# A change to a kernel

A Trainium2 kernel in raw Bass. Each change is traced through the code before it is run; then its result is given, and at the end why.

## The inputs

From the reference program:

~~~python
D_MODEL = 1024
BATCH = 1
SEQ = 512
DEPTH = 1
D_MIX = 2 * D_MODEL
D_CONV = D_MIX // 2
D_LRU = D_MIX - D_CONV
CONV_GROUPS = 8
LRU_HEADS = 8
LRU_HEAD_DIM = D_LRU // LRU_HEADS
CONV_KERNEL = 31
SHORT_CONV = 4
LRU_C = 8.0
D_IN = 3 * D_CONV + 2 * D_LRU
EPS = 1e-6
N_META = 16
GRID_W = 64
Q_BLOCK = 128
ROPE_THETA = 10000.0
MLA_HEADS = 4
Q_LORA = 256
KV_LORA = 128
NOPE_DIM = 128
ROPE_DIM = 64
V_DIM = 128
QK_DIM = NOPE_DIM + ROPE_DIM
GQA_HEADS = 4
GQA_KV_HEADS = 2
GQA_DIM = 128
AXIAL_HALF = GQA_DIM // 2
MLA_WIDTH = MLA_HEADS * V_DIM
GQA_WIDTH = GQA_HEADS * GQA_DIM
MIX_WIDTH = MLA_WIDTH + GQA_WIDTH
IN_SPLITS = (Q_LORA, KV_LORA, ROPE_DIM, GQA_HEADS * GQA_DIM, GQA_KV_HEADS * GQA_DIM, GQA_KV_HEADS * GQA_DIM)
IN_COLS = sum(IN_SPLITS)
IN_OFFSETS = tuple(int(o) for o in np.cumsum(IN_SPLITS)[:-1])
N_EXPERTS = 32
TOP_K = 4
D_FF = D_MODEL
SWIGLU_LIMIT = 7.0
SWIGLU_ALPHA = 1.702
RMS_EPS = 1e-6
LN_EPS = 1e-5
DEEPNORM_ALPHA = (2.0 * DEPTH) ** 0.25
def setup_inputs(seed=0):
    out = dict(first_inputs(seed))
    for name, value in second_inputs(seed + 1).items():
        if name != "x":
            out[name + "_2"] = value
    return out
def setup_inputs(seed=0):
    import zlib
    import numpy as np
    out = dict(_drawn_inputs(seed))
    spreads = {}
    factors = {'dw_b': 4.444,
     'cln_b': 6.888,
     'pw2_b': 3.803,
     'br': 8.0,
     'bi': 4.67,
     'g_q_a_2': 4.67,
     'g_q_gqa_2': 5.606,
     'g_k_gqa_2': 5.089,
     'b_router_2': 3.538,
     'b_gate_up_2': 8.0,
     'b_down_2': 6.41,
     'ln2_b_2': 2.853}
    for name, (base, spread) in spreads.items():
        noise = np.random.default_rng([zlib.crc32(name.encode()), seed]).standard_normal(out[name].shape)
        drawn = base * np.exp(spread * noise) if base else spread * noise
        out[name] = __import__('jax').numpy.asarray(drawn.astype(out[name].dtype))
    for name, factor in factors.items():
        out[name] = (out[name] * factor).astype(out[name].dtype)
    return out
~~~

## The kernel

This version passes the check below. Parts that the changes do not touch are left out, as marked.

~~~python
from contextlib import ExitStack
import math
import concourse.bass as bass
from concourse import mybir
F32 = mybir.dt.float32
F32R = mybir.dt.float32r
I32 = mybir.dt.int32
U32 = mybir.dt.uint32
ALU = mybir.AluOpType
ACT = mybir.ActivationFunctionType
AX = mybir.AxisListType
P = 128
D = 1024
KD = D // P
T = 512
TC = T // P
META = 16
L = T + META
LC = TC + 1
# ... lines 20 to 26 left out
HM = 4
NOPE, ROPE = 128, 64
# ... lines 29 to 76 left out
ADDED = [sum(max(x - 1, 0) for x in FIRST_TAPS[:j]) for j in range(9)]
class Steps:
    def __init__(self, eng, sem):
        self.eng, self.sem, self.n = eng, sem, 0
    def go(self, ins):
        self.n += 1
        ins.then_inc(self.sem, 1)
    def wait(self):
        self.eng.wait_ge(self.sem, self.n)
    def link(self, ins):
        self.go(ins)
        self.wait()
def program(nc, a, out, h1_dram, y_dram):
    slot_rows = nc.dram_tensor("slot_rows", (P * BLOCKS, 2), F32, kind="Internal").ap()
    slot_blocks = slot_rows.rearrange("(p b) w -> p b w", b=BLOCKS)
    with ExitStack() as ctx:
        sems = {}
        def sig(name):
            if name not in sems:
                sems[name] = ctx.enter_context(nc.semaphore(name))
            return sems[name]
        def sb(name, shape, dt=F32):
            return ctx.enter_context(nc.sbuf_tensor(name, shape, dt))
        ps = ctx.enter_context(nc.psum_tensor("ps", [P, 8, 512], F32))
# ... lines 101 to 103 left out
        qk_rows = sb("qk_rows", [P, 2 * P + E])
        small = sb("small", [P, 512])
        split = sb("split", [P, 2, SPLITS, D], F32R)
        xTs = sb("xTs", [P, 2, KD, P], F32R)
# ... lines 108 to 113 stand in the diff
        FILL_AT = ARENA - 842
        arena = sb("arena", [P, ARENA])
        slots = sb("slots", [P, 36])
        bgu = sb("bgu", [P, 2 * D], F32R)
        eo = sb("eo", [P, P], F32R)
        hTm = sb("hTm", [P, 2, KD, META], F32R)
        def ch(name, k=0, n=1):
            o = CHAN[name][0] + k
            return chan[:, o:o + n]
        def cst(name, lo=0, hi=None, p=P):
            o, n = CONST[name]
            return const[0:p, o + lo:o + (n if hi is None else hi)]
# ... lines 126 to 135 stand in the diff
                if len(shape) == 3:
                    v = v.rearrange("p (a b c) -> p a b c", b=shape[1], c=shape[2])
                return v
        m1 = Area()
# ... lines 140 to 168 left out
        flat = [x[:].rearrange("p a k n -> p (a k n)").rearrange("p (k n) -> p k n", n=T) for x in (xTs, aTs)]
        hT_hi, hT_low = halves(flat[0]) + halves(flat[1]), halves(hT_rest) + [bgu[:, q * T:(q + 1) * T] for q in range(4)]
        vc_hi = halves(Area(AT_LRU).take(KD, T, of=arena_r))
        v_tmp = Area(AT_LRU).take(KD, T)
        vc_lo = halves(Area(AT_VC).take(KD, T, of=arena_r))
        scs_lo = halves(Area(AT_V).take(KD, T, of=arena_r))
        scs_hi = hT_hi
        ylru_lo = halves(Area(AT_Y).take(KD, T, of=arena_r))
# ... lines 177 to 215 stand in the diff
        xe = m3.take(D)
        ysb = m3.take(D)
        actv = m3.take(D)
        glu = m3.take(2, T)
# ... lines 220 to 287 left out
        def rows_of(t):
            return P if t < TC else META
        BANK_QN = [4 + j for j in range(HM)]
        ONE = cst("one")
        IDENT = cst("ident")
# ... lines 293 to 303 left out
        def last_use(n):
# ... lines 305 to 314 left out
            if n == T_Q:
                return sig("qp_ps"), TC
            if n == T_KV:
                return sig("vm_ps"), LC
            return sig("w_lo"), N_SPLIT + 4 * (n - T_O + 1)
        ORDER = [TC] + list(range(TC))
        Z_UNITS = [(0, t) for t in ORDER] + [(1, t) for t in range(TC)] + [(2, t) for t in range(LC)]
        Z_WIDE = (448, 512, 512)
# ... lines 323 to 328 stand in the diff
        TURN_BANK = (0, 2, 4, 4)
        BIAS_BANK = (4, 5, 6, 2)
        loads_before = [len([n for n in range(N_PHASE1) if n % RING1 == s_]) if s_ < RING1 else 0 for s_ in range(SLOTS)]
        def both_rows(tt, e):
            ident = cst("ident")
            return tt(eo[:], ident[:, bass.ds(e, 1)].to_broadcast([P, P]), ident[:, bass.ds(e + E, 1)].to_broadcast([P, P]),
# ... lines 335 to 380 left out
        def mix_free(eng, n):
            if n == 2:
                eng.wait_ge(sig("scores_ps"), len(UNITS))
# ... lines 384 to 393 left out
        def _(sp):
# ... lines 395 to 398 left out
            def load(n, dst, src):
                if n >= RING1:
                    sp.wait_ge(*last_use(n - RING1))
                sp.dma_start(dst, src).then_inc(tile_ready[n % RING1], 16)
# ... lines 403 to 417 left out
            for n in range(N_IN2):
                g, kk = n // 2, n % 2
# ... lines 420 to 464 left out
        def _(pool):
# ... lines 466 to 491 left out
            for j in range(KD):
                for q in range(1, FIRST_TAPS[j]):
                    at = ADDED[j] + q - 1
                    pool.wait_ge(sig("tap_made"), MADE[j] + q + 1)
                    if at > 0:
                        pool.wait_ge(sig("tap_added"), at)
                    G.tensor_tensor(vc[:, j, :], vc[:, j, :], tap_out[:, at % 4, :], ALU.add).then_inc(sig("tap_added"), 1)
            pool.wait_ge(sig("slots_stored"), 16)
            pool.wait_ge(sig("u_taken"), N_IN)
            pool.dma_start(gate1[:], a["rows"][:, ROWS["gate_b"]:ROWS["gate_b"] + D].partition_broadcast(P)).then_inc(sig("gateb_in"), 16)
            pool.dma_start(x2[:], a["x"].rearrange("(t p) d -> p t d", p=P)).then_inc(sig("xtok_in"), 16)
            pool.wait_ge(sig("pw2_ready"), 2 * N_PW2)
            pool.dma_start(rows1.rearrange("p a b -> p (a b)"),
                           a["rows"][:, ROWS["final_g"]:ROWS["final_g"] + 3 * D].partition_broadcast(P)).then_inc(sig("rows1_in"), 16)
            pool.dma_start(h[0:META, TC, :], a["meta_tokens_2"][:, :]).then_inc(sig("meta_in"), 16)
            def load_rows(dst, name, n, signal):
                pool.dma_start(dst, a["rows"][:, ROWS[name]:ROWS[name] + n].partition_broadcast(P)).then_inc(signal, 16)
            pool.wait_ge(sig("h_ready"), LC)
            pool.dma_start(tab[:, 0:TC, :], a["tab"][0:T, :].rearrange("(t p) n -> p t n", p=P)).then_inc(sig("tab_in"), 16)
            pool.dma_start(tab[0:META, TC, :], a["tab"][T:L, :]).then_inc(sig("tab_in"), 16)
# ... lines 512 to 588 left out
            with pool.Fori(1, n_items) as m:
                def load_slots(dst, item, signal):
                    b = pool.value_load(bint[0:1, bass.ds(item, 1)], min_val=0, max_val=BLOCKS - 1)
                    pool.dma_start(dst.rearrange("p (o w) -> p o w", o=1), slot_blocks[:, bass.ds(b, 1), :]).then_inc(signal, 16)
# ... lines 593 to 608 left out
        def _(pe):
            mm = nc.tensor.matmul
# ... lines 611 to 630 left out
            def attention(pe):
                mm = nc.tensor.matmul
                def scores(u):
                    hh, qt = UNITS[u]
                    b = 2 * (u % 2)
                    q = slice(qt * P, (qt + 1) * P)
# ... lines 637 to 651 stand in the diff
                        pe.wait_ge(sig("probT"), 2 * u)
                    pe.wait_ge(sig("prob"), u + 1)
                    for c in range(TC):
                        i = nc.tensor.transpose(ps[:, 4, c * P:(c + 1) * P], pr[:, u % 2, c * P:(c + 1) * P], IDENT)
                    i = nc.tensor.transpose(ps[0:META, 5, 0:P], pr[:, u % 2, T:L], IDENT)
                    i.then_inc(sig("probT_ps"), 1)
                def weigh(u):
                    hh, qt = UNITS[u]
                    pe.wait_ge(sig("probT"), 2 * (u + 1))
                    if u >= 2:
                        pe.wait_ge(sig("o_taken"), u - 1)
                    for c in range(LC):
                        r = rows_of(c)
                        if hh < HM:
                            val = vm[0:r, c, hh * P:(hh + 1) * P]
                        else:
# ... lines 668 to 684 stand in the diff
                    i = nc.tensor.transpose(ps[:, TURN_BANK[t] + k // 4, (k % 4) * P:(k % 4 + 1) * P], o_tok[:, t, k * P:(k + 1) * P], IDENT)
                i.then_inc(sig("oT_ps"), 1)
            def item_index(one, bank):
                for c in range(TC):
                    i = mm(ps[:, bank, 0:2], one[:, c, :], dcur[:, c, :], start=(c == 0), stop=(c == TC - 1))
# ... lines 690 to 694 left out
            def experts(pe):
# ... lines 696 to 740 left out
                with pe.Fori(0, n_items) as i:
# ... lines 742 to 746 left out
                    def pair(p, banks, lhs, k, start, stop):
                        for n_ in range(2):
# ... lines 749 to 751 left out
                            product(c, banks, lhs, k + n_, 1, 0, False, False).then_inc(sig("hi_used"), 1)
# ... lines 753 to 800 left out
            for kk in range(KD):
                pe.wait_ge(sig("xsq"), kk + 1)
                mm(ps[:, 4, :], cst("mean"), rep[:, kk % 2, :], start=(kk == 0), stop=(kk == KD - 1)).then_inc(sig("xsq_summed"), 1)
# ... lines 804 to 824 left out
            for n in range(N_IN):
                if n >= 2:
                    pe.wait_ge(sig("u_taken"), n - 1)
                dst = [ps[:, 2 * (n % 2) + half, :] for half in range(2)]
# ... lines 829 to 899 left out
            def turn_h(i):
# ... lines 901 to 909 left out
                for k in range(KD):
                    dst = ps[:, b, k * META:(k + 1) * META] if t == TC else ps[:, b + k // 4, (k % 4) * P:(k % 4 + 1) * P]
# ... lines 912 to 914 left out
            def z_half(unit, kk):
# ... lines 916 to 925 left out
                for q in range(4):
                    k = 4 * kk + q
                    for x_, w_ in THREE:
                        i = mm(ps[0:r, Z_BANK[unit], 0:wd], hz[t][:, x_, k, :], w[w_][:, q, :],
                               start=(k == 0 and (x_, w_) == (0, 0)), stop=(k == KD - 1 and (x_, w_) == (0, 1)))
                if kk == 1:
                    i.then_inc(sig("z_ready"), 1)
                elif unit + 1 == LC:
                    i.then_inc(sig("z_used"), 1)
            def turn_a(o):
                t = ORDER[o]
# ... lines 937 to 943 stand in the diff
                    src = zA[0:r, t, j * P:(j + 1) * P] if j < 3 else kr_two[o % 2][0:r, :]
                    i = nc.tensor.transpose(ps[:, 0, j * P:j * P + r], src, cst("ident", 0, r, r))
                i.then_inc(sig("turned_ps"), 1)
# ... lines 947 to 954 stand in the diff
            turn_h(0)
            turn_h(1)
            z_half(0, 0)
# ... lines 958 to 986 left out
            pe.wait_ge(sig("turned"), LC)
            for j in range(HM):
                pe.wait_ge(sig("z"), LC + TC + j + 1)
# ... lines 990 to 996 stand in the diff
                           wq[:, k, :].rearrange("p (h n) -> p h n", h=HM)[:, :, P:192], start=(k == 0), stop=(k == 1))
                i.then_inc(sig("qp_ps"), 1)
            wait_tile(pe, T_KV)
            wkv = tile(T_KV)[:, 0:D]
            pe.wait_ge(sig("z"), 2 * LC + TC)
# ... lines 1002 to 1032 stand in the diff
            def mixed(n, t):
                if n < 2 or t == 0:
                    pe.wait_ge(sig("w_lo"), N_SPLIT + 4 * (n + 1))
                pe.wait_ge(sig("oT_lo"), 2 * (t + 1))
                half, g = n % 2, n // 2
                w = [x.rearrange("p (k n) -> p k n", k=4) for x in mix_parts(n)]
                for kk in range(4):
# ... lines 1040 to 1085 left out
        def _(act):
# ... lines 1087 to 1132 left out
            def weights_high(s):
# ... lines 1134 to 1138 left out
                A(split_parts(s)[0][:, c_], tile(ring_tile(s))[:, c_], ACT.Copy).then_inc(sig("w_hi"), 1)
# ... lines 1140 to 1147 left out
            for k in range(KD):
                act.wait_ge(sig("hT"), k + 1)
                A(hT_hi[k], hT[:, k, :], ACT.Copy).then_inc(sig("hT_hi"), 1)
            weights_high(-N_INR)
            weights_high(-N_INR + 1)
            for n in range(18):
# ... lines 1154 to 1158 left out
                if n < KD:
                    for q in range(FIRST_TAPS[n]):
# ... lines 1161 to 1164 left out
                        else:
                            at = ADDED[n] + q - 1
                            if at >= 4:
                                act.wait_ge(sig("tap_added"), at - 3)
                            A(tap_out[:, at % 4, :], src, ACT.Copy, scale=w).then_inc(sig("tap_made"), 1)
# ... lines 1170 to 1189 left out
            for k in range(KD):
                act.wait_ge(sig("v_pass"), 2 * KD + k + 1)
                A(vc_hi[k], vc[:, k, :], ACT.Copy).then_inc(sig("v_act"), 1)
            gate_sig(N_IN - 1)
            weights_high(1)
            for n in range(N_PW2):
                for m in (2 * n, 2 * n + 1):
# ... lines 1197 to 1199 left out
                    A(scs_hi[m], scs[:, m, :], ACT.Copy).then_inc(sig("parts_hi"), 1)
                weights_high(n + 2)
            split_done(act, N_PW2 - 1)
            for k in range(4):
                A(ylru_hi[k], ylru[:, k, :], ACT.Copy).then_inc(sig("parts_hi"), 1)
# ... lines 1205 to 1217 left out
            def h_out(i):
                t = ORDER[i]
                for q in range(2):
                    act.wait_ge(sig("hT2_ps"), max(2 * i + q + 1, 2))
                    A(hz[t][:, 0, 4 * q:4 * q + 4, :], turned_h(i, q), ACT.Copy).then_inc(sig("hT2"), 1)
            def z_out(unit):
# ... lines 1224 to 1227 left out
                A(z[0:r, t, :], ps[0:r, Z_BANK[unit], 0:wd], ACT.Copy).then_inc(sig("z"), 1)
# ... lines 1229 to 1234 left out
            def a_out(o):
                t = ORDER[o]
                r = rows_of(t)
                tk = slice(t * P, t * P + r)
# ... lines 1239 to 1243 left out
                A(krT[:, tk], ps[:, 0, 3 * P:3 * P + r], ACT.Copy).then_inc(sig("turned"), 1)
            def b_out(t):
                act.wait_ge(sig("turned_ps"), AT_B + t + 1)
                A(qgT[:, :, t * P:(t + 1) * P], ps[:, 1, :].rearrange("p (h n) -> p h n", h=4), ACT.Copy).then_inc(sig("turned"), 1)
            def c_out(t):
                r = rows_of(t)
                act.wait_ge(sig("turned_ps"), AT_C + t + 1)
                A(kgT[:, :, t * P:t * P + r], ps[:, 2 + t % 2, 0:256].rearrange("p (h n) -> p h n", h=2)[:, :, 0:r], ACT.Copy).then_inc(sig("turned"), 1)
            nc.scalar.preload_act_table_set("natural_log_exp_and_others")
            W_Z = N_PW2 + N_OUT
# ... lines 1254 to 1307 left out
            for j in range(HM):
                act.wait_ge(sig("qkn_ps"), j + 1)
                A(qnT[:, j, :], ps[:, BANK_QN[j], :], ACT.Copy).then_inc(sig("qkn"), 1)
            def values_out(t):
                r = rows_of(t)
                act.wait_ge(sig("vm_ps"), t + 1)
                A(vm[0:r, t, :], ps[0:r, BANK_QN[t] if t < TC else 2, :], ACT.Copy).then_inc(sig("vm"), 1)
            for t in range(LC):
                c_out(t)
                if t < HM:
                    act.wait_ge(sig("qkn_ps"), HM + t + 1)
                    A(knT[:, t, 0:T], ps[:, BANK_QN[t], :], ACT.Copy).then_inc(sig("qkn"), 1)
                if t >= 1:
                    values_out(t - 1)
            act.wait_ge(sig("qkn_ps"), 2 * HM + 1)
            A(knT[:, :, T:L], ps[:, 3, 0:HM * META].rearrange("p (h n) -> p h n", h=HM), ACT.Copy).then_inc(sig("qkn"), 1)
# ... lines 1324 to 1330 stand in the diff
                act.wait_ge(sig("nmax"), u + 1)
                if u >= 2:
                    act.wait_ge(sig("probT_ps"), u - 1)
                A(pr[:, u % 2, :].rearrange("p (a b) -> p a b", a=2), ps[:, 2 * (u % 2):2 * (u % 2) + 2, 0:HALF], ACT.Exp,
                  bias=nmaxs[:, u:u + 1], scale=scale, accum_out=psums[:, u:u + 1]).then_inc(sig("prob"), 1)
            def turned(u):
# ... lines 1337 to 1339 left out
                A(pT[:, u % 2, 0:T], ps[:, 4, :], ACT.Copy).then_inc(sig("probT"), 1)
                A(pT[0:META, u % 2, T:LC * P], ps[0:META, 5, 0:P], ACT.Copy).then_inc(sig("probT"), 1)
            def mix_high(i):
                n, kk = i // 4, i % 4
# ... lines 1344 to 1348 left out
                dst = mix_parts(n)[0]
                A(dst[:, kk * 512:(kk + 1) * 512], tile(T_O + n)[:, kk * 512:(kk + 1) * 512], ACT.Copy,
                  scale=ch("g_o", 4 * (n // 2) + kk)).then_inc(sig("w_hi"), 1)
# ... lines 1352 to 1358 left out
            def oT_high(t):
                act.wait_ge(sig("oT_ps"), t + 1)
                for q in range(2):
                    A(oT[t][:, 0, 4 * q:4 * q + 4, :], ps[:, TURN_BANK[t] + q, :].rearrange("p (k n) -> p k n", k=4), ACT.Copy).then_inc(sig("oT"), 1)
            def h1_rstd(t):
                act.wait_ge(sig("ln_var"), t + 1)
                st.link(A(ln_ln[:, t:t + 1], bn_mv[:, t, 1:2], ACT.Ln, bias=cst("eps5")))
                A(ln_rstd[:, t:t + 1], ln_ln[:, t:t + 1], ACT.Exp, scale=-0.5).then_inc(sig("ln_rstd"), 1)
            def h1_out(t):
                act.wait_ge(sig("h1T_ps"), t + 1)
                for q in range(2):
                    A(h1T[:, t % 2, 4 * q:4 * q + 4, :], ps[:, OUT_BANK[t] + q, :].rearrange("p (k n) -> p k n", k=4), ACT.Copy).then_inc(sig("h1T"), 1)
# ... lines 1371 to 1390 left out
            A(bgu[:], bgu_raw, ACT.Copy).then_inc(sig("bgu_hi"), 1)
            act.wait_ge(sig("bias_in"), 48)
            A(bdown, bdown_raw, ACT.Copy).then_inc(sig("bgu_hi"), 1)
            h1_rstd(0)
# ... lines 1395 to 1403 stand in the diff
            for t in range(TC - 1):
                gate_exp(t)
            h1_out(3)
# ... lines 1407 to 1410 left out
            A(gT, ps[:, 5, :], ACT.Copy).then_inc(sig("gT"), 1)
            def high(x, q, bank, signal):
                A(x[:, 0, 4 * q:4 * q + 4, :], ps[:, bank, :].rearrange("p (k n) -> p k n", k=4), ACT.Copy).then_inc(signal, 1)
# ... lines 1414 to 1418 left out
            def output(n):
# ... lines 1420 to 1422 left out
                A(ysb, ps[:, 4:6, :].rearrange("p a b -> p (a b)"), ACT.Copy, scale=gate_s[:]).then_inc(sig("y_ready"), 1)
            with act.Fori(0, n_items) as i:
                def split_high(lo, hi):
                    for c in range(lo, hi):
# ... lines 1427 to 1432 left out
                        A(split[:, 0, c % SPLITS, :], chunk(c), ACT.Copy).then_inc(sig("hi_ready"), 1)
# ... lines 1434 to 1465 left out
        def _(dve):
# ... lines 1467 to 1501 left out
            def one_tap(j, bank):
# ... lines 1503 to 1508 left out
                dst = ps[:, 4 + j % 4, :] if in_bank[j] else vc[:, j, :]
# ... lines 1510 to 1534 left out
            def weights_low(s):
                dve.wait_ge(sig("w_hi"), split_count(s))
                split_free(dve, s)
                c_ = slice(0, split_wide(s))
                hi, lo = split_parts(s)
                V.tensor_tensor(lo[:, c_], tile(ring_tile(s))[:, c_], hi[:, c_], ALU.subtract).then_inc(sig("w_lo"), 1)
            def lru_vec(j):
                r, ig, s, al = (lru[:, q, :] for q in range(4))
                dve.wait_ge(sig("logs"), j + 1)
                V.tensor_tensor(r, r, s, ALU.subtract).then_inc(sig("logd"), 1)
# ... lines 1545 to 1554 left out
            for k in range(KD):
                dve.wait_ge(sig("hT_hi"), k + 1)
                V.tensor_tensor(hT_low[k], hT[:, k, :], hT_hi[k], ALU.subtract).then_inc(sig("hT_low"), 1)
# ... lines 1558 to 1562 left out
            for n in range(N_IN):
# ... lines 1564 to 1572 left out
                elif n < 16:
# ... lines 1574 to 1578 left out
                    x_ = xs[:, j % 2, :]
                    at = 0
                    for q in range(1, STAPS):
                        if q >= 2:
                            conv_taps(1)
                            dve.wait_ge(sig("dve_step"), at)
                        i = V.scalar_tensor_tensor(x_, lxb[:, j % 2, q:q + T], ch("sc_w", j * STAPS + q), x_, ALU.mult, ALU.add)
                        if q < STAPS - 1:
                            st.go(i)
                            at = st.n
# ... lines 1589 to 1594 left out
                else:
# ... lines 1596 to 1602 left out
                    if n == 19:
                        dve.wait_ge(sig("mod_cols"), 2)
                        for k in range(KD):
                            V.tensor_tensor(vc[:, k, :], vc[:, k, :], ps[:, 4, :], ALU.subtract).then_inc(sig("v_pass"), 1)
# ... lines 1607 to 1614 left out
                        for k in range(KD):
                            dve.wait_ge(sig("v_act"), 2 * KD + k + 1)
                            V.tensor_tensor(vc_lo[k], vc[:, k, :], vc_hi[k], ALU.subtract).then_inc(sig("v_pass"), 1)
# ... lines 1618 to 1624 left out
            for k in range(4, KD):
                dve.wait_ge(sig("parts_hi"), k - 3)
                V.tensor_tensor(ylru_lo[k], ylru[:, k, :], ylru_hi[k], ALU.subtract).then_inc(sig("parts"), 1)
# ... lines 1628 to 1632 left out
            for n in range(N_PW2):
# ... lines 1634 to 1636 left out
                for m in (2 * n, 2 * n + 1):
                    dve.wait_ge(sig("parts_hi"), 4 + m + 1)
                    V.tensor_tensor(scs_lo[m], scs[:, m, :], scs_hi[m], ALU.subtract).then_inc(sig("parts"), 1)
                weights_low(n + 2)
            for k in range(4):
                dve.wait_ge(sig("parts_hi"), 4 + KD + k + 1)
                V.tensor_tensor(ylru_lo[k], ylru[:, k, :], ylru_hi[k], ALU.subtract).then_inc(sig("parts"), 1)
# ... lines 1644 to 1678 left out
            def norm_apply(i):
                t = ORDER[i]
                r = rows_of(t)
                st.link(V.scalar_tensor_tensor(h[0:r, t, :], h[0:r, t, :], bn_mv[0:r, t, 0:1], rows1[0:r, 1, :], ALU.subtract, ALU.mult))
                dve.wait_ge(sig("emb_rstd"), i + 1)
                V.scalar_tensor_tensor(h[0:r, t, :], h[0:r, t, :], emb_rstd[0:r, t:t + 1], rows1[0:r, 2, :], ALU.mult, ALU.add).then_inc(sig("h_ready"), 1)
            def h_low(i):
                t = ORDER[i]
                for q in range(2):
                    dve.wait_ge(sig("hT2"), max(2 * i + q + 1, 2))
# ... lines 1689 to 1695 stand in the diff
            weights_low(W_Z)
            norm_stats(0)
            norm_apply(1)
# ... lines 1699 to 1701 left out
            weights_low(W_Z + 1)
# ... lines 1703 to 1709 left out
            def z_sums(unit):
                g, t = Z_UNITS[unit]
                r = rows_of(t)
                z, n_, at = ((zA, 3, 0), (zB, 4, 3), (zC, 2, 7))[g]
# ... lines 1714 to 1725 left out
            rope = rtmp[:, 0, :]
            rope2 = rtmp[:, 1, :]
            def rotate(dst1, dst2, x1, x2_, cos, sin, t1, t2, signal=None):
                st.go(V.tensor_tensor(t1, x1, cos, ALU.mult))
                st.link(V.tensor_tensor(t2, x2_, sin, ALU.mult))
                st.link(V.tensor_tensor(dst1, t1, t2, ALU.subtract))
                st.go(V.tensor_tensor(t1, x1, sin, ALU.mult))
                st.link(V.tensor_tensor(t2, x2_, cos, ALU.mult))
                i = V.tensor_tensor(dst2, t1, t2, ALU.add)
                if signal is None:
                    st.link(i)
                else:
                    i.then_inc(signal, 1)
            def rotate_a(o):
# ... lines 1740 to 1747 left out
                c1, s1 = tab[0:r, t, 0:32], tab[0:r, t, 32:64]
                kr = kr_two[o % 2][0:r, :]
                x1, x2_ = zA[0:r, t, 384:416], zA[0:r, t, 416:448]
                rotate(kr[:, 0:32], kr[:, 32:64], x1, x2_, c1, s1, rope[0:r, 0:32], rope2[0:r, 0:32])
                V.tensor_copy(kr[:, 64:128], kr[:, 0:64]).then_inc(sig("rotated"), 1)
            def rotate_heads(unit):
                g, t = Z_UNITS[unit]
                r = rows_of(t)
                z, n_, at, col0, first, two = ((zB, 4, 0, 0, AT_B, 2), (zC, 2, 4, P, AT_C, 4))[g - 1]
                dve.wait_ge(sig("z_rstd"), unit + 1)
                dve.wait_ge(sig("turned_ps"), first + max(t + 1 - two, 0))
# ... lines 1759 to 1764 left out
                t1 = rope[0:r, 0:n_ * 64].rearrange("p (h a n) -> p h a n", h=n_, a=2)
                t2 = rope2[0:r, 0:n_ * 64].rearrange("p (h a n) -> p h a n", h=n_, a=2)
# ... lines 1767 to 1773 left out
            weights_low(W_Z + 2)
            z_sums(3)
            weights_low(W_Z + 3)
            z_sums(4)
# ... lines 1778 to 1786 stand in the diff
            def rotate_c(t):
# ... lines 1788 to 1817 stand in the diff
                dve.wait_ge(sig("scores_ps"), u + 1)
                st.link(V.tensor_reduce(nmaxs[:, u:u + 1], ps[:, 2 * (u % 2):2 * (u % 2) + 2, 0:HALF], AX.XY, ALU.max))
                V.tensor_scalar(nmaxs[:, u:u + 1], nmaxs[:, u:u + 1], -scale, None, ALU.mult).then_inc(sig("nmax"), 1)
            def output(u):
                hh, qt = UNITS[u]
# ... lines 1823 to 1825 left out
                V.tensor_scalar(o_tok[:, qt, hh * P:(hh + 1) * P], ps[:, 6 + u % 2, 0:P], psums[:, u:u + 1], None, ALU.mult).then_inc(sig("o_taken"), 1)
            def mix_low(i):
                n, kk = i // 4, i % 4
# ... lines 1829 to 1833 left out
                V.scalar_tensor_tensor(lo[:, c_], tile(T_O + n)[:, c_], ch("g_o", 4 * (n // 2) + kk), hi[:, c_], ALU.mult, ALU.subtract).then_inc(sig("w_lo"), 1)
# ... lines 1835 to 1840 left out
            def oT_low(t):
                for q in range(2):
                    dve.wait_ge(sig("oT"), 2 * t + q + 1)
                    V.tensor_tensor(oT[t][:, 1, 4 * q:4 * q + 4, :], ps[:, TURN_BANK[t] + q, :].rearrange("p (k n) -> p k n", k=4),
                                    oT[t][:, 0, 4 * q:4 * q + 4, :], ALU.subtract).then_inc(sig("oT_lo"), 1)
# ... lines 1846 to 1865 left out
            V.tensor_tensor(bgu[E:2 * E, :], bgu_raw[E:2 * E, :], bgu[E:2 * E, :], ALU.subtract).then_inc(sig("bgu_lo"), 1)
            V.tensor_tensor(bdown[2 * E:3 * E, :], bdown_raw[2 * E:3 * E, :], bdown[2 * E:3 * E, :], ALU.subtract).then_inc(sig("bgu_lo"), 1)
# ... lines 1868 to 1907 left out
            def one_hot(dst, expert):
                V.tensor_tensor(dst, cst("iota").rearrange("p (o e) -> p o e", o=1).to_broadcast([P, TC, P]),
                                posm[:, :, expert:expert + 1].to_broadcast([P, TC, P]), ALU.is_equal).then_inc(sig("oh_ready"), 1)
            def low(x, q, bank, signal):
                V.tensor_tensor(x[:, 1, 4 * q:4 * q + 4, :], ps[:, bank, :].rearrange("p (k n) -> p k n", k=4),
                                x[:, 0, 4 * q:4 * q + 4, :], ALU.subtract).then_inc(signal, 1)
# ... lines 1914 to 2141 left out
~~~

## The check

Each version is built for the chip and then run in the instruction-level simulator with its race detector on. The run must end, and the outputs must be finite and agree with the reference within bounds. A version can fail by a data race, a semaphore race, a deadlock, NaN or inf, wrong values, a read of memory that it has not written, or a refusal by the build. The simulator fills memory that was never written with NaN and refuses most reads of bytes that still belong to an earlier tile.

## Change 1, to the kernel above

~~~diff
--- before.py
+++ after.py
@@ -108,6 +108,11 @@
         aTs = sb("aTs", [P, 2, KD, P], F32R)
         ARENA = 29760
         R_FROM, R_TO = 2048, 27552
+        with nc.sbuf_tensor("arena_k", [P, HM * L], F32R) as arena_k:
+            pass
+        with nc.sbuf_tensor("arena_to_g", [P, R_TO], F32):
+            with nc.sbuf_tensor("arena_g", [P, 2 * L], F32R) as arena_g:
+                pass
         with nc.sbuf_tensor("arena_head", [P, R_FROM], F32):
             with nc.sbuf_tensor("arena_r", [P, R_TO - R_FROM], F32R) as arena_r:
                 pass
@@ -126,10 +131,10 @@
         class Area:
             def __init__(self, at=0):
                 self.at = at
-            def take(self, *shape, of=None):
+            def take(self, *shape, of=None, base=R_FROM):
                 n = math.prod(shape)
                 assert self.at + n <= ARENA, (self.at, n)
-                v = arena[:, self.at:self.at + n] if of is None else of[:, self.at - R_FROM:self.at - R_FROM + n]
+                v = arena[:, self.at:self.at + n] if of is None else of[:, self.at - base:self.at - base + n]
                 self.at += n
                 if len(shape) == 2:
                     v = v.rearrange("p (a b) -> p a b", b=shape[1])
@@ -177,39 +182,52 @@
         ylru_hi = halves(Area(AT_VC).take(4, T, of=arena_r)) + halves(Area(AT_LXB).take(4, T, of=arena_r))
         x2 = Area(0).take(TC, D)
         m2 = Area(0)
-        qnT = m2.take(HM, T)
+        squares_at = Area(0)
+        knT_lo = m2.take(HM, L, of=arena_k, base=0)
         rtmp = m2.take(2, 384)
         tab = m2.take(LC, 192)
         assert m2.at <= KD * T
         m2 = Area(KD * T)
         qanT = m2.take(2, T)
         kvanT = m2.take(L)
-        krT = m2.take(L)
-        qpT = m2.take(2, T)
+        krT, krT_lo = m2.take(L, of=arena_r), m2.take(L, of=arena_r)
+        qp2 = m2.take(4, P, of=arena_r)
         AT_H = m2.at
         pr = Area(KD * T).take(2, L)
         wrouter = Area(AT_H - KD * E).take(KD, E)
         h = m2.take(LC, D)
+        kgT_lo = [Area(m2.at - D + g * L).take(L, of=arena_r) for g in range(2)]
+        m2.take(32)
         after_h = m2.at
         hz = [xTs, aTs, m2.take(2, KD, P, of=arena_r), m2.take(2, KD, P, of=arena_r), hTm]
-        m2.take(2 * P - P)
+        m2.take(P - 48)
         at_z = m2.at
         zA = m2.take(LC, 448)
         zB = m2.take(TC, 512)
         zC = m2.take(LC, 512)
-        knT = m2.take(HM, L)
-        qgT = m2.take(4, T)
-        kgT = m2.take(2, L)
+        knT = m2.take(HM, L, of=arena_r)
+        qgT = m2.take(4, T, of=arena_r)
+        kgT = m2.take(2, L, of=arena_g, base=R_TO)
+        heads = lambda x: x.rearrange("p (h n) -> p h n", n=P)
+        qnT, qnT_lo = [x[:].rearrange("p a k n -> p (a k n)").rearrange("p (h n) -> p h n", h=HM) for x in (xTs, aTs)]
+        qgT_lo = bgu[:].rearrange("p (h n) -> p h n", h=4)
+        zC_r = Area(at_z + 448 * LC + 512 * TC).take(LC, 512, of=arena_r)
+        rope_pair = lambda x: x.rearrange("p a (h n) -> p a h n", n=P)
+        qpT = [[(0, rope_pair(zC_r[:, 0:2, 0:256]))], [(0, rope_pair(zC_r[:, 2:4, 0:256]))], [(0, qp2.rearrange("p (a h) n -> p a h n", a=2))],
+               [(0, rope_pair(zC_r[:, 4:5, 0:256])), (2, rope_pair(Area(at_z + 3840).take(1, 256, of=arena_r)))]]
         rot = m2.take(9 * P)
         kr_two = [rot[:, 8 * P:9 * P], rot[:, 7 * P:8 * P]]
         m2 = Area(at_z)
         vm = m2.take(LC, 512)
         pT = m2.take(2, LC * P)
         junk = Area(ARENA - D).take(D)
-        o_junk = zC[:, 3:5, 0:256]
-        qrot = Area(at_z + 5 * 512).take(TC, 256)
+        o_junk = rtmp.rearrange("p a n -> p (a n)")[:, 0:512].rearrange("p (a b) -> p a b", a=2)
+        qrot = Area(at_z + 5 * 512).take(2, 512)
         o_tok = Area(after_h).take(TC, D)
         oT = [xTs, aTs, Area(2048).take(2, KD, P, of=arena_r), Area(after_h).take(2, KD, P, of=arena_r)]
+        def rope_ps(t, first, part):
+            n = 2 * part.shape[1]
+            return ps[:, BANK_QN[t], first * P:(first + n) * P].rearrange("p (a h n) -> p a h n", h=2, n=P)
         h1 = h
         h1T = Area(KD * T).take(2, KD, P)
         m3 = Area(0)
@@ -323,6 +341,11 @@
         Z_BANK = [1, 4, 5, 6, 7] + [4, 5, 6, 7] + [4, 5, 6, 7, 3]
         Z_ENDS = (LC, LC + TC, 2 * LC + TC)
         AT_A, AT_B, AT_C, AT_QP = 0, LC, LC + TC, 2 * LC + TC
+        LO_B, LO_QN = LC, LC + TC
+        LO_C, LO_KN = [LO_QN + HM + 2 * t for t in range(TC)] + [LO_QN + 3 * HM], [LO_QN + HM + 2 * t + 1 for t in range(TC)]
+        LO_QP = LO_QN + 3 * HM + 2
+        LO_END = LO_QP + TC
+        QP_DONE = [2 * HM + 1 + n for n in (1, 2, 3, 5)]
         HALF = L // 2
         UNITS = [(hh, qt) for qt in range(TC) for hh in range(8)]
         OUT_BANK = (6, 0, 2, 4)
@@ -637,15 +660,19 @@
                     if u >= 2:
                         pe.wait_ge(sig("prob"), u - 1)
                     keys = [(ps[:, b + n, 0:HALF], slice(n * HALF, (n + 1) * HALF)) for n in range(2)]
-                    for dst, kk in keys:
-                        if hh < HM:
-                            mm(dst, qnT[:, hh, q], knT[:, hh, kk], start=True, stop=False)
-                        else:
-                            i = mm(dst, qgT[:, hh - HM, q], kgT[:, (hh - HM) // 2, kk], start=True, stop=True)
-                    for dst, kk in keys:
-                        if hh < HM:
-                            pb = ROPE * (hh % 2)
-                            i = mm(dst, qpT[pb:pb + ROPE, hh // 2, q], krT[pb:pb + ROPE, kk], start=False, stop=True)
+                    if hh < HM:
+                        mine = (qnT[:, hh, q], qnT_lo[:, hh, q]), (knT[:, hh, :], knT_lo[:, hh, :])
+                    else:
+                        mine = (qgT[:, hh - HM, q], qgT_lo[:, hh - HM, q]), (kgT[:, (hh - HM) // 2, :], kgT_lo[(hh - HM) // 2])
+                    for x_, w_ in ((0, 0), (0, 1), (1, 0)):
+                        for dst, kk in keys:
+                            i = mm(dst, mine[0][x_], mine[1][w_][:, kk], start=((x_, w_) == (0, 0)), stop=(hh >= HM and x_ == 1))
+                    if hh < HM:
+                        first, part = qpT[qt][-1] if hh >= qpT[qt][-1][0] else qpT[qt][0]
+                        j = hh - first
+                        for kr in (krT, krT_lo):
+                            for dst, kk in keys:
+                                i = mm(dst, part[:, j // 2, j % 2, :], kr[:, kk], start=False, stop=(kr is krT_lo))
                     i.then_inc(sig("scores_ps"), 1)
                 def turn(u):
                     if u >= 1:
@@ -668,17 +695,18 @@
                             val = zC[0:r, c, 256 + (hh - HM) // 2 * P:256 + ((hh - HM) // 2 + 1) * P]
                         i = mm(ps[:, 6 + u % 2, 0:P], pT[0:r, u % 2, c * P:(c + 1) * P], val, start=(c == 0), stop=(c == LC - 1))
                     i.then_inc(sig("o_ps"), 1)
-                pe.wait_ge(sig("qkn"), 2 * HM + 1)
-                pe.wait_ge(sig("qpT"), TC)
+                pe.wait_ge(sig("qk_lo"), LO_END)
                 scores(0)
                 scores(1)
                 for u in range(len(UNITS)):
                     turn(u)
+                    if u >= 1:
+                        weigh(u - 1)
                     if u >= len(UNITS) - 2:
                         turn_o(u - len(UNITS) + 2)
                     if u + 2 < len(UNITS):
                         scores(u + 2)
-                    weigh(u)
+                weigh(len(UNITS) - 1)
             def turn_o(t):
                 pe.wait_ge(sig("o_norm"), 2 * (t + 1))
                 for k in range(KD):
@@ -937,7 +965,7 @@
                 r = rows_of(t)
                 pe.wait_ge(sig("rotated"), AT_A + o + 1)
                 if o >= 1:
-                    pe.wait_ge(sig("turned"), o)
+                    pe.wait_ge(sig("qk_lo"), o)
                 for j in range(4):
                     if j < 2 and t == TC:
                         continue
@@ -947,8 +975,10 @@
             def turn_heads(t, n_, src, bank, first):
                 r = rows_of(t)
                 pe.wait_ge(sig("rotated"), first + t + 1)
-                if t >= 1:
-                    pe.wait_ge(sig("turned"), first + t)
+                if n_ == 4 and t >= 1:
+                    pe.wait_ge(sig("qk_lo"), LO_B + t)
+                if n_ == 2 and t >= 2:
+                    pe.wait_ge(sig("qk_lo"), LO_C[t - 2] + 1)
                 for j in range(n_):
                     i = nc.tensor.transpose(ps[:, bank, j * P:j * P + r], src[0:r, j * P:(j + 1) * P], cst("ident", 0, r, r))
                 i.then_inc(sig("turned_ps"), 1)
@@ -990,7 +1020,7 @@
                 for k in range(2):
                     i = mm(ps[:, BANK_QN[j], :], wq[:, k, j * 192:j * 192 + P], qanT[:, k, :], start=(k == 0), stop=(k == 1))
                 i.then_inc(sig("qkn_ps"), 1)
-            pe.wait_ge(sig("turned"), LC + TC)
+            pe.wait_ge(sig("qk_lo"), LO_B + TC)
             for t in range(TC):
                 for k in range(2):
                     i = mm(ps[:, t // 2, t % 2 * 256:(t % 2 + 1) * 256], qanT[:, k, t * P:(t + 1) * P],
@@ -1002,31 +1032,29 @@
             def values(t):
                 r = rows_of(t)
                 if t < TC:
-                    pe.wait_ge(sig("qkn"), HM + t + 1)
+                    pe.wait_ge(sig("qk_lo"), LO_KN[t] + 1)
                 else:
-                    pe.wait_ge(sig("turned"), 2 * LC + TC)
+                    pe.wait_ge(sig("qk_lo"), LO_C[TC] + 1)
                 bank = BANK_QN[t] if t < TC else 2
                 mm(ps[0:r, bank, :], kvanT[:, t * P:t * P + r],
                    wkv.rearrange("p (h n) -> p h n", h=HM)[:, :, P:256], start=True, stop=True).then_inc(sig("vm_ps"), 1)
             for t in range(LC):
                 turn_heads(t, 2, rot[:, t % 4 * 256:t % 4 * 256 + 256], 2 + t % 2, AT_C)
                 if t < HM:
-                    pe.wait_ge(sig("qkn"), t + 1)
+                    pe.wait_ge(sig("qk_lo"), LO_QN + t + 1)
                     mm(ps[:, BANK_QN[t], :], wkv[:, t * 256:t * 256 + P], kvanT[:, 0:T], start=True, stop=True).then_inc(sig("qkn_ps"), 1)
                 if t >= 1:
                     values(t - 1)
+            pe.wait_ge(sig("qk_lo"), LO_C[TC - 1] + 1)
             for j in range(HM):
                 i = mm(ps[:, 3, j * META:(j + 1) * META], wkv[:, j * 256:j * 256 + P], kvanT[:, T:L], start=True, stop=True)
             i.then_inc(sig("qkn_ps"), 1)
             values(TC)
             for t in range(TC):
                 pe.wait_ge(sig("rotated"), AT_QP + t + 1)
-                if t < 2:
-                    pe.wait_ge(sig("vm"), t + 1)
-                else:
-                    pe.wait_ge(sig("qpT"), t - 1)
-                for j in range(2):
-                    i = nc.tensor.transpose(ps[:, BANK_QN[t % 2], j * P:(j + 1) * P], qrot[:, t, j * P:(j + 1) * P], IDENT)
+                pe.wait_ge(sig("vm"), t + 1)
+                for j in range(HM):
+                    i = nc.tensor.transpose(ps[:, BANK_QN[t], j * P:(j + 1) * P], qrot[:, t % 2, j * P:(j + 1) * P], IDENT)
                 i.then_inc(sig("qpT_ps"), 1)
             pe.wait_ge(sig("vm"), LC)
             attention(pe)
@@ -1324,7 +1352,8 @@
             values_out(TC)
             for t in range(TC):
                 act.wait_ge(sig("qpT_ps"), t + 1)
-                A(qpT[:, :, t * P:(t + 1) * P], ps[:, BANK_QN[t % 2], 0:256].rearrange("p (h n) -> p h n", h=2), ACT.Copy).then_inc(sig("qpT"), 1)
+                for first, part in qpT[t]:
+                    A(part, rope_ps(t, first, part), ACT.Copy).then_inc(sig("qkn"), 1)
             def probs(u):
                 hh, qt = UNITS[u]
                 scale = (NOPE + ROPE) ** -0.5 if hh < HM else P ** -0.5
@@ -1395,9 +1424,9 @@
             h1_rstd(1)
             h1_out(0)
             h1_rstd(2)
-            h1_rstd(3)
             h1_out(1)
             h1_out(2)
+            h1_rstd(3)
             def gate_exp(t):
                 act.wait_ge(sig("best"), t + 1)
                 A(gates[:, t, :], v8[:, t, 0:TOPK], ACT.Exp, bias=nv0[:, t:t + 1], accum_out=gsum[:, t:t + 1]).then_inc(sig("gate_exp"), 1)
@@ -1689,7 +1718,7 @@
                     V.tensor_tensor(hz[t][:, 1, 4 * q:4 * q + 4, :], turned_h(i, q), hz[t][:, 0, 4 * q:4 * q + 4, :], ALU.subtract).then_inc(sig("hT_lo"), 1)
             W_Z = N_PW2 + N_OUT
             ss = z_ss.rearrange("p (t s) -> p t s", t=LC)
-            sq_two = [qnT[:, x, :] for x in range(2)]
+            sq_two = [squares_at.take(T) for x in range(2)]
             st.link(V.memset(z_ss, 1.0))
             norm_stats(TC)
             norm_apply(0)
@@ -1778,9 +1807,58 @@
             weights_low(W_Z + 4)
             dve.wait_ge(sig("tab_in"), 32)
             dve.wait_ge(sig("rows2_in"), 16)
+            def lo_of(low_, ps_, high_):
+                V.tensor_tensor(low_, ps_, high_, ALU.subtract).then_inc(sig("qk_lo"), 1)
+            def kr_low(o):
+                t = ORDER[o]
+                tk = slice(t * P, t * P + rows_of(t))
+                dve.wait_ge(sig("turned"), o + 1)
+                lo_of(krT_lo[:, tk], ps[:, 0, 3 * P:3 * P + rows_of(t)], krT[:, tk])
+            def qg_low(t):
+                dve.wait_ge(sig("turned"), AT_B + t + 1)
+                tk = slice(t * P, (t + 1) * P)
+                lo_of(qgT_lo[:, :, tk], ps[:, 1, :].rearrange("p (h n) -> p h n", h=4), qgT[:, :, tk])
+            def kg_low(t):
+                r = rows_of(t)
+                dve.wait_ge(sig("turned"), AT_C + t + 1)
+                for g in range(2):
+                    i = V.tensor_tensor(kgT_lo[g][:, t * P:t * P + r], ps[:, 2 + t % 2, g * P:g * P + r], kgT[:, g, t * P:t * P + r], ALU.subtract)
+                i.then_inc(sig("qk_lo"), 1)
+            def qn_low(j):
+                dve.wait_ge(sig("qkn"), j + 1)
+                lo_of(qnT_lo[:, j, :], ps[:, BANK_QN[j], :], qnT[:, j, :])
+            def kn_low(j):
+                dve.wait_ge(sig("qkn"), HM + j + 1)
+                lo_of(knT_lo[:, j, 0:T], ps[:, BANK_QN[j], :], knT[:, j, 0:T])
+            def qp_low(t):
+                dve.wait_ge(sig("qkn"), QP_DONE[t])
+                for first, part in qpT[t]:
+                    lower = part[ROPE:P]
+                    i = V.tensor_tensor(lower, rope_ps(t, first, part)[ROPE:P], lower, ALU.subtract)
+                i.then_inc(sig("qk_lo"), 1)
+            def rotate_qp(t):
+                dve.wait_ge(sig("qp_ps"), t // 2 * 2 + 2)
+                qv = ps[:, t // 2, t % 2 * 256:(t % 2 + 1) * 256].rearrange("p (h b n) -> p h b n", h=HM, b=2)
+                dv = qrot[:, t % 2, :].rearrange("p (h d b n) -> p h d b n", h=HM, d=2, b=2)
+                c1 = tab[:, t, 0:32].rearrange("p (o n) -> p o n", o=1).to_broadcast([P, HM, 32])
+                s1 = tab[:, t, 32:64].rearrange("p (o n) -> p o n", o=1).to_broadcast([P, HM, 32])
+                t1 = rope[:, 0:128].rearrange("p (h n) -> p h n", h=HM)
+                t2 = rope2[:, 0:128].rearrange("p (h n) -> p h n", h=HM)
+                both = lambda x: x.rearrange("p h (o n) -> p h o n", o=1).to_broadcast([P, HM, 2, 32])
+                st.go(V.tensor_tensor(t1, qv[:, :, 0, :], c1, ALU.mult))
+                st.link(V.tensor_tensor(t2, qv[:, :, 1, :], s1, ALU.mult))
+                if t >= 2:
+                    dve.wait_ge(sig("qpT_ps"), t - 1)
+                st.link(V.tensor_tensor(dv[:, :, :, 0, :], both(t1), both(t2), ALU.subtract))
+                st.go(V.tensor_tensor(t1, qv[:, :, 0, :], s1, ALU.mult))
+                st.link(V.tensor_tensor(t2, qv[:, :, 1, :], c1, ALU.mult))
+                V.tensor_tensor(dv[:, :, :, 1, :], both(t1), both(t2), ALU.add).then_inc(sig("rotated"), 1)
+                dve.wait_ge(sig("rotated"), AT_QP + t + 1)
             for i in range(LC):
                 rotate_a(i)
                 dve.wait_ge(sig("rotated"), AT_A + i + 1)
+                if i >= 2:
+                    kr_low(i - 2)
             def rotate_b(t):
                 rotate_heads(LC + t)
                 dve.wait_ge(sig("rotated"), AT_B + t + 1)
@@ -1788,30 +1866,44 @@
                 rotate_heads(LC + TC + t)
                 dve.wait_ge(sig("rotated"), AT_C + t + 1)
             z_sums(LC)
+            kr_low(3)
             z_sums(LC + 1)
+            kr_low(4)
             rotate_b(0)
             z_sums(LC + 2)
             rotate_b(1)
             z_sums(LC + 3)
+            weights_low(W_Z + 5)
+            qg_low(0)
             rotate_b(2)
-            weights_low(W_Z + 5)
+            qg_low(1)
             rotate_b(3)
+            qg_low(2)
             z_sums(LC + TC)
             z_sums(LC + TC + 1)
-            for t in range(LC):
-                rotate_c(t)
+            rotate_c(0)
+            qg_low(3)
+            for t in range(LC - 1):
+                if t >= 1:
+                    rotate_c(t)
                 if t + 2 < LC:
                     z_sums(LC + TC + t + 2)
+            for j in range(HM):
+                qn_low(j)
+            rotate_c(LC - 1)
             for t in range(TC):
-                dve.wait_ge(sig("qp_ps"), t + 1)
-                qv = ps[:, t // 2, t % 2 * 256:(t % 2 + 1) * 256].rearrange("p (h b n) -> p h b n", h=HM, b=2)
-                dv = qrot[:, t, :].rearrange("p (h b n) -> p h b n", h=HM, b=2)
-                c1 = tab[:, t, 0:32].rearrange("p (o n) -> p o n", o=1).to_broadcast([P, HM, 32])
-                s1 = tab[:, t, 32:64].rearrange("p (o n) -> p o n", o=1).to_broadcast([P, HM, 32])
-                t1 = rope[:, 0:128].rearrange("p (h n) -> p h n", h=HM)
-                t2 = rope2[:, 0:128].rearrange("p (h n) -> p h n", h=HM)
-                rotate(dv[:, :, 0, :], dv[:, :, 1, :], qv[:, :, 0, :], qv[:, :, 1, :], c1, s1, t1, t2, sig("rotated"))
-                dve.wait_ge(sig("rotated"), AT_QP + t + 1)
+                kg_low(t)
+                kn_low(t)
+                if t in (1, 2):
+                    rotate_qp(t - 1)
+            kg_low(TC)
+            dve.wait_ge(sig("qkn"), 2 * HM + 1)
+            lo_of(knT_lo[:, :, T:L], ps[:, 3, 0:HM * META].rearrange("p (h n) -> p h n", h=HM), knT[:, :, T:L])
+            rotate_qp(2)
+            qp_low(0)
+            rotate_qp(3)
+            for t in range(1, TC):
+                qp_low(t)
             def nmax(u):
                 hh, qt = UNITS[u]
                 scale = (NOPE + ROPE) ** -0.5 if hh < HM else P ** -0.5
~~~

### Trace

1. Hunks in order.
- `arena_k` and `arena_g`: F32R views of the arena at word 0 and at word 27552.
- `take` gains `base`.
- Layout: `knT_lo`, `krT_lo`, `qp2`, `kgT_lo`, `qnT`/`qnT_lo` in `xTs`/`aTs`, `qgT_lo` in `bgu`, `qpT` in `zC`, `o_junk` in `rtmp`.
- Constants `LO_*` and `QP_DONE`.
- PE: three-product scores; `weigh` one unit later; `turned`/`qkn` waits become `qk_lo`; rope transposes use banks 4 to 7.
- ACT: rope copies count on `qkn`; `h1_rstd(3)` moves.
- DVE: squares at word 0, low parts, duplicated `qrot`, new order.

2. Arena words. `knT_lo` is 0..2112, `rtmp` 2112..2880, `tab` 2880..3840, under the 4096 assert. Then `qanT` is 4096..5120, `kvanT` ..5648, `krT` ..6176, `krT_lo` ..6704, `qp2` ..7216. `h` is 7216..12336, the pad ends at 12368, the two `hz` tiles end at 16464, and `P - 48` gives `at_z` = 16544. `zA` ends at 18784, `zB` at 20832, `zC` at 23392, `knT` at 25504, `qgT` at 27552, `kgT` at 28608, `rot` at 29760 = `ARENA`. `qgT` ends exactly at `R_TO`, where `kgT` begins. The views retrace the arena, so SBUF does not grow.

3. Do the new homes destroy live data? `kgT_lo` spans 11312..12368: `h[:, TC]` and the pad. That row is normalised and turned first in `ORDER`; `kg_low` follows projections made from it. `o_tok` starts at 12368, so it is clear. `qnT` in `xTs`/`aTs` is written after `qkn_ps`, whose matmuls need the z outputs of the group C units; all z matmuls that read `hz[0]` and `hz[1]` appear to come earlier on PE, though lines 958-986 are left out. The Trainium skill's tensor engine page says matmuls start and complete in program order. `bgu` is refilled only by `A(bgu[:], bgu_raw, ACT.Copy)`, after attention. Squares at 0..1024 precede every `kn_low`, which comes after the last `z_sums`.

4. `qpT` in `zC[:, :, 0:256]`: the k columns are last read by `rotate_c`, and `rotate_qp`, the transposes and the ACT copy follow through `rotated` and `qpT_ps`. Values stay in columns 256:512. The last part at 16544+3840 = 20384 begins where `pT` ends (19104+1280 = 20384). `qrot` 19104..20128 shares with `pT`, which is written only after attention starts. `wrouter` is 6960..7216, over `qp2`; its load wait is not printed, but its old place lay over rope columns of query tiles 2 and 3 read until unit 27, whereas `qp2` ends with tile 2.

5. Counts of `qk_lo` on DVE: five `kr_low` (5), four `qg_low` (9), four `qn_low` (13), then `kg_low`/`kn_low` pairs to 21, `kg_low(4)` 22, tail 23, four `qp_low` 27. `LO_QN` = 9, `LO_C` = [13, 15, 17, 19, 21], `LO_KN` = [14, 16, 18, 20], `LO_END` = 27; all agree. `qkn`: 4 + 4 + 1 = 9, then 10, 11, 12 and 14, because tile 3 has two copies. `QP_DONE` = [10, 11, 12, 14] agrees.

6. Can the a turns lock? `rotate_a(2)` precedes `kr_low(0)`; `kr_low(0)` needs `turn_a(0)`, which needs only the first rotation. `turn_a(4)` waits `qk_lo` >= 4, met by `kr_low(3)` after `z_sums(LC)`. So unit 5's projection must not sit behind `turn_a(4)` on PE, nor its copy behind the last a copy on ACT. Those orders are left out; this stays a possible fault. The b turns: `qg_low(0)` gives 6 for `turn_heads(1)`, `qg_low(1)` 7, `qg_low(2)` 8. `rotate_c(0)` needs all b turns in `turned_ps`, not `qg_low(3)`, so it is free.

7. The c loop. PE t=0: turn in bank 2, then key matmul at `qk_lo` 10. t=1: bank 3, key matmul at 11, `values(0)` at 15. DVE does `qn_low` to 13, `rotate_c(4)` needs `turned_ps` 10 (met by c turn 0), `kg_low(0)` 14, `kn_low(0)` 15. t=2 waits 14, `values(1)` 17; `kn_low(1)` gives 17 before `rotate_qp(0)`. t=4 waits 18 and `values(3)` 21. The tail in bank 3 waits 20, and `values(TC)` in bank 2 waits 22. ACT reaches `c_out(4)` after `values_out(2)`. No cycle.

8. PSUM banks. Each low reads after ACT's copy signal, and PE rewrites after `qk_lo`. Does PE write bank 0 while DVE reads it in `rotate_qp(0)`? `t // 2 * 2 + 2` waits for both tiles' matmuls of the bank. Rope transpose t uses bank 4+t after `vm` >= t+1. `kg_low` and `qp_low` signal on their last instruction; the Trainium skill gives VectorE as strict FIFO, so the signal stands behind the earlier reads.

9. End of rope: `rotate_qp(2)` waits `qpT_ps` >= 1, reached with `rotated` 15 and `vm` 1. `qp_low(0)` needs `qkn` 10, and `rotate_qp(3)` needs `qpT_ps` 2. `qrot[:, t % 2]` is thus free on reuse. Are the values right? `dv` holds two copies of each head, so partitions 0:64 hold the high part and 64:128 become `ps - high`. `krT` repeats its 64 rows, so one product with `krT` and one with `krT_lo` give the full rope score. For tile 3, heads 2 and 3 take the second part with `first` = 2.

10. Operands: `rope_ps(...)[ROPE:P]` is PSUM and `lower` is the one SBUF input; both start at 64. Matmul operands are F32R on both sides, each written through an F32R view by ACT or DVE. All columns exist: `knT_lo` 0:512 plus tail, `kgT_lo` by five tiles, `krT_lo` by five. Each score bank has one start at (0,0) and its stop on the last product.

11. `weigh(u - 1)` after `turn(u)`: `turn(u)` needs `prob` u+1, so DVE must issue `nmax(u)` before `output(u - 1)`. That loop is left out. `scores(u + 2)` needs `prob` u+1, already met. `turn_o(0)` at u=30 still follows `weigh(29)`, and all scores were issued by u=29, so `xTs` and `aTs` are dead as `qnT` and `qnT_lo`.

12. `o_junk` is now 2112..2624, inside `oT[2]` (2048..4096). A norm of tile 3 running beside `oT_high(2)` would clash. Its writer and place are left out. This remains open. `h1_rstd(3)` after `h1_out(2)` holds if `h1T_ps` 3 does not need tile 3's statistics; that order is also left out.

13. Weighing: no printed line yields a fault. The riskiest new access is the overwriting of key, query and z banks by PE while DVE still subtracts; the `qk_lo` waits, whose counts all agree, close it. The open risks are `o_junk` under `oT[2]` and unseen queue orders. A pass is forecast.

Verdict before the run: it passes the check (chance of passing: 73 in 100).

### Result

The version passed the check. It also gave the right result on a Trainium2 chip.

## Why change 1 passed

A near version failed with a data race:

~~~text
PsumBankConflict: PSUM bank conflict (core 0): DVE READ(ps) and the earlier PE WRITE(ps) both use PSUM bank 0, partitions 0-31, and nothing orders them: the earlier instruction is PE instruction #1661 and engine DVE is only synchronized with PE instructions through #1646.
Prior Instruction I-2718 :  PE Matmult out=[dt.float32@ps_set+256:[[4096, 128], [1, 128]]] in=[dt.float32@const_set:[[858, 128], [1, 128]], dt.float32@arena_set+16800:[[29760, 128], [1, 128]]] start_tensor_calc=True stop_tensor_calc=True is_transpose=True tile_size=(128, 128) tile_position=(0, 0) 
[cut]
~~~

From that version to this one:

~~~diff
--- before.py
+++ after.py
@@ -966,10 +966,8 @@
                 pe.wait_ge(sig("rotated"), AT_A + o + 1)
                 if o >= 1:
-                    pe.wait_ge(sig("turned"), o)
+                    pe.wait_ge(sig("qk_lo"), o)
                 for j in range(4):
                     if j < 2 and t == TC:
                         continue
-                    if j == 3 and o >= 1:
-                        pe.wait_ge(sig("qk_lo"), o)
                     src = zA[0:r, t, j * P:(j + 1) * P] if j < 3 else kr_two[o % 2][0:r, :]
                     i = nc.tensor.transpose(ps[:, 0, j * P:j * P + r], src, cst("ident", 0, r, r))
@@ -1840,5 +1838,5 @@
                 i.then_inc(sig("qk_lo"), 1)
             def rotate_qp(t):
-                dve.wait_ge(sig("qp_ps"), t + 1)
+                dve.wait_ge(sig("qp_ps"), t // 2 * 2 + 2)
                 qv = ps[:, t // 2, t % 2 * 256:(t % 2 + 1) * 256].rearrange("p (h b n) -> p h b n", h=HM, b=2)
                 dv = qrot[:, t % 2, :].rearrange("p (h d b n) -> p h d b n", h=HM, d=2, b=2)
@@ -1897,11 +1895,13 @@
                 kg_low(t)
                 kn_low(t)
-                if t >= 1:
+                if t in (1, 2):
                     rotate_qp(t - 1)
             kg_low(TC)
             dve.wait_ge(sig("qkn"), 2 * HM + 1)
             lo_of(knT_lo[:, :, T:L], ps[:, 3, 0:HM * META].rearrange("p (h n) -> p h n", h=HM), knT[:, :, T:L])
-            rotate_qp(TC - 1)
-            for t in range(TC):
+            rotate_qp(2)
+            qp_low(0)
+            rotate_qp(3)
+            for t in range(1, TC):
                 qp_low(t)
             def nmax(u):
~~~

The place most likely to break was PSUM bank 0 in `turn_a`. ACT's copy used to be the last reader of each tile's turn. Now `kr_low(o)` has DVE read `ps[:, 0, 3 * P:...]` after that copy, so PE must wait for DVE before any transpose into the bank. `pe.wait_ge(sig("qk_lo"), o)`, ahead of the `j` loop, does this: `kr_low` supplies the first five increments in order.

The near version waited for `turned` there, ACT's signal, and held back only `j == 3` on `qk_lo`. Its message shows a PE transpose written at `ps` offset 256, from arena word 16800. `zA` starts at 16544, so this is tile 0, `j = 2`, which is `o = 1` in `ORDER`. Among the printed DVE reads only `kr_low(0)` fits, on columns 384 onward, a different address in the same bank: `kr_low(1)` waits for `turned` 2, which comes after this turn. Besides the rotations, `kr_low(0)` and these transposes both wait only for `turned` to reach 1, so nothing orders one against the other. The other differing lines, in `rotate_qp` and its place among the `qp_low` calls, concern later reads that this message does not reach.

The deciding rule is in the Trainium skill's PSUM page: two engines on one bank and quadrant collide even at disjoint columns, so guarding only the rewritten columns is too little. The message agrees: it names bank 0, partitions 0-31, although the two column ranges are apart. By the page the near version would collide on a chip if the accesses overlap (not run).

The trace in hindsight. The forecast was right. Step 8 decided it: "Each low reads after ACT's copy signal, and PE rewrites after `qk_lo`". It did not single out `turn_a`'s earlier columns of bank 0, but its rule covers them, and the counts in steps 5 to 7 recount correctly; the message's word 16800 also fits `zA` at 16544. One word of step 3 is false: `bgu` is not refilled "only" by the ACT copy, because `V.tensor_tensor(bgu[E:2 * E, :], ...)` writes part of it too; that line reads the copy's result, so it also comes after attention and the conclusion stands. Steps 3, 4, 6, 11 and 12 rested in part on left-out lines: the z matmul order, the `wrouter` load, the a-turn queue order, the `output` loop and `o_junk` under `oT[2]`. The passing run settles those doubts for the simulator, and the chip run gave the right result; neither shows which left-out line protects `o_junk`.

To carry over. When a change adds a second engine as a late reader of a PSUM bank, check that the writer's wait covers that reader before its first write anywhere in the bank's shared quadrants, not only before the columns being read.
